# Second layer norm's tail moved onto PSUM operands, with the vector/pool shift split changed, one weight split delayed, and filler matmuls at launch and between layers

A Trainium2 kernel in raw Bass, reviewed for correctness before it was run.

## The reference

~~~python
import math
import jax, jax.numpy as jnp
from jax import lax
import numpy as np
D_MODEL = 1024
BATCH = 1
SEQ = 256
DEPTH = 2
DEC_BATCH = 8
DEC_SEQ = 8
PAST_LEN = 2048
PAGE_SIZE = 128
BRANCH_W = D_MODEL // 2
H_A = 4
DH_A = BRANCH_W // H_A
H_B = 4
DH_B = BRANCH_W // H_B
H_C = 4
DH_C = BRANCH_W // H_C
W_D = BRANCH_W
CONV_W = 3
N_BRANCH = 4
D_FF = 4 * D_MODEL
CHUNK = 64
ROPE_BASE = 10000.0
LN_EPS = 1e-5
NEG_BIG = -1e30
GATE_CLAMP = 1.0 - 1e-6
ALPHA = (2 * DEPTH) ** 0.25
BETA = (8 * DEPTH) ** -0.25
SPLIT_SIZES = (BRANCH_W,) * 4 + (H_A, H_A) + (BRANCH_W,) * 4 + (BRANCH_W,) * 4 + (BRANCH_W,) * 3
P_IN = 15 * BRANCH_W + 2 * H_A
kernel_name = 'hybrid_mlstm_ret_hgrn2_conv_step'
def _split_cols(z):
    parts, off = [], 0
    for s in SPLIT_SIZES:
        parts.append(z[..., off:off + s])
        off += s
    return parts
def _layer_norm(x, g, b):
    xf = x.astype(jnp.float32)
    mu = jnp.mean(xf, -1, keepdims=True)
    xc = xf - mu
    var = jnp.mean(jnp.square(xc), -1, keepdims=True)
    return xc * lax.rsqrt(var + LN_EPS) * g + b
def _head_rms(h, w):
    hn = h * lax.rsqrt(jnp.mean(jnp.square(h), -1, keepdims=True) + LN_EPS)
    return hn.reshape(h.shape[:2] + (-1,)) * w
def _head_ln(h, w):
    hc = h - jnp.mean(h, -1, keepdims=True)
    hn = hc * lax.rsqrt(jnp.mean(jnp.square(hc), -1, keepdims=True) + LN_EPS)
    return hn.reshape(h.shape[:2] + (-1,)) * w
def _rope(x, pos):
    half = x.shape[-1] // 2
    inv = ROPE_BASE ** (-jnp.arange(half, dtype=jnp.float32) / half)
    ang = pos[:, None] * inv[None, :]
    cos = jnp.cos(ang)[None, :, None, :]
    sin = jnp.sin(ang)[None, :, None, :]
    x1, x2 = x[..., :half], x[..., half:]
    return jnp.concatenate([x1 * cos - x2 * sin, x1 * sin + x2 * cos], -1)
def _to_chunks(a, c):
    b, t = a.shape[:2]
    return jnp.moveaxis(a.reshape((b, t // c, c) + a.shape[2:]), 1, 0)
def _from_chunks(a):
    nc, b, c = a.shape[:3]
    return jnp.moveaxis(a, 0, 1).reshape((b, nc * c) + a.shape[3:])
def _mlstm_chunked(q, k, v, ig, lf, C0, n0, m0):
    c = math.gcd(q.shape[1], CHUNK)
    xs = tuple(_to_chunks(a, c) for a in (q, k, v, ig, lf))
    causal = jnp.tril(jnp.ones((c, c), bool))
    def step(carry, inp):
        C, n, m = carry
        qc, kc, vc, ic, fc = inp
        b = jnp.swapaxes(jnp.cumsum(fc, axis=1), 1, 2)
        ic = jnp.swapaxes(ic, 1, 2)
        a = b + m[..., None]
        D = b[..., :, None] - b[..., None, :] + ic[..., None, :]
        D = jnp.where(causal, D, NEG_BIG)
        m_t = jnp.maximum(a, jnp.max(D, -1))
        w_inter = jnp.exp(a - m_t)
        s = jnp.einsum('bthd,bshd->bhts', qc, kc) * jnp.exp(D - m_t[..., None])
        num = (jnp.einsum('bhts,bshd->bthd', s, vc)
               + jnp.einsum('bthk,bhkv->bthv', qc, C) * jnp.swapaxes(w_inter, 1, 2)[..., None])
        den = jnp.sum(s, -1) + jnp.einsum('bthk,bhk->bht', qc, n) * w_inter
        den = jnp.swapaxes(jnp.maximum(jnp.abs(den), jnp.exp(-m_t)), 1, 2)
        h = num / den[..., None]
        bL = b[..., -1]
        g_last = bL[..., None] - b + ic
        m_new = jnp.maximum(bL + m, jnp.max(g_last, -1))
        w_s = jnp.exp(g_last - m_new[..., None])
        dec = jnp.exp(bL + m - m_new)
        C_new = dec[..., None, None] * C + jnp.einsum('bhs,bshk,bshv->bhkv', w_s, kc, vc)
        n_new = dec[..., None] * n + jnp.einsum('bhs,bshk->bhk', w_s, kc)
        return (C_new, n_new, m_new), h
    (C, n, m), hs = lax.scan(step, (C0, n0, m0), xs)
    return _from_chunks(hs), C, n, m
def _retention_chunked(q, k, v, log_gamma, S0):
    c = math.gcd(q.shape[1], CHUNK)
    xs = tuple(_to_chunks(a, c) for a in (q, k, v))
    idx = jnp.arange(c, dtype=jnp.float32)
    rel = idx[:, None] - idx[None, :]
    dec = jnp.where(rel >= 0, jnp.exp(log_gamma[:, None, None] * jnp.maximum(rel, 0.0)), 0.0)
    inter = jnp.swapaxes(jnp.exp(log_gamma[:, None] * (idx + 1.0)[None, :]), 0, 1)[None, :, :, None]
    to_end = jnp.exp(log_gamma[:, None] * (c - 1.0 - idx)[None, :])
    chunk_dec = jnp.exp(log_gamma * c)[None, :, None, None]
    def step(S, inp):
        qc, kc, vc = inp
        s = jnp.einsum('bthd,bshd->bhts', qc, kc) * dec
        o = jnp.einsum('bhts,bshv->bthv', s, vc) + jnp.einsum('bthk,bhkv->bthv', qc, S) * inter
        S_new = chunk_dec * S + jnp.einsum('hs,bshk,bshv->bhkv', to_end, kc, vc)
        return S_new, o
    S, os_ = lax.scan(step, S0, xs)
    return _from_chunks(os_), S
def _gla_chunked(q, k, v, g, S0):
    c = math.gcd(q.shape[1], CHUNK)
    xs = tuple(_to_chunks(a, c) for a in (q, k, v, g))
    causal = jnp.tril(jnp.ones((c, c), bool))[None, :, :, None, None]
    def step(S, inp):
        qc, kc, vc, gc = inp
        Bc = jnp.cumsum(gc, axis=1)
        diff = jnp.where(causal, Bc[:, :, None] - Bc[:, None, :], 0.0)
        wdec = jnp.where(causal, jnp.exp(diff), 0.0)
        A = jnp.einsum('bthk,bshk,btshk->bhts', qc, kc, wdec)
        o = jnp.einsum('bhts,bshv->bthv', A, vc) + jnp.einsum('bthk,bhkv->bthv', qc * jnp.exp(Bc), S)
        BL = Bc[:, -1]
        S_new = jnp.exp(BL)[..., None] * S + jnp.einsum('bshk,bshv->bhkv', kc * jnp.exp(BL[:, None] - Bc), vc)
        return S_new, o
    S, os_ = lax.scan(step, S0, xs)
    return _from_chunks(os_), S
def _short_conv(u, buf, w):
    t = u.shape[1]
    full = jnp.concatenate([buf.astype(u.dtype), u], axis=1)
    y = full[:, 0:t] * w[0]
    for j in range(1, CONV_W):
        y = y + full[:, j:j + t] * w[j]
    return y, full[:, -(CONV_W - 1):]
def _layer(x, pos, st, p, lb):
    (w_in, b_gate_a, norm_a, norm_b, norm_c, conv_w, w_branch, w_gate, b_gate,
     w_out, ln1_g, ln1_b, ln2_g, ln2_b, w_up, w_down) = p
    C0, n0, m0, Sr0, Sh0, buf0 = st
    f32 = jnp.float32
    bsz, t, _ = x.shape
    z = jnp.einsum('btd,dp->btp', x, w_in).astype(f32)
    (q_a, k_a, v_a, o_a, i_a, f_a, q_b, k_b, v_b, g_b,
     q_c, f_c, i_c, g_c, x_d, bg_d, cg_d) = _split_cols(z)
    heads = lambda a, h: a.reshape(bsz, t, h, -1)
    ig = i_a + b_gate_a[:H_A]
    lf = jax.nn.log_sigmoid(f_a + b_gate_a[H_A:])
    hA, C1, n1, m1 = _mlstm_chunked(heads(q_a, H_A), heads(k_a, H_A) * DH_A ** -0.5, heads(v_a, H_A),
                                    ig, lf, C0, n0, m0)
    yA = jax.nn.sigmoid(o_a) * _head_rms(hA, norm_a)
    log_gamma = jnp.log(1.0 - 2.0 ** (-5.0 - jnp.arange(H_B, dtype=f32)))
    qb = _rope(heads(q_b, H_B), pos)
    kb = _rope(heads(k_b, H_B), pos) * DH_B ** -0.5
    hB, Sr1 = _retention_chunked(qb, kb, heads(v_b, H_B), log_gamma, Sr0)
    yB = jax.nn.silu(g_b) * _head_ln(hB, norm_b)
    lbh = lb.reshape(H_C, DH_C)
    fc = heads(f_c, H_C)
    kc = (1.0 - lbh) * jax.nn.sigmoid(-fc)
    log_f = jnp.log1p(-jnp.minimum(kc, GATE_CLAMP))
    hC, Sh1 = _gla_chunked(jax.nn.silu(heads(q_c, H_C)), kc, heads(i_c, H_C), log_f, Sh0)
    yC = jax.nn.silu(g_c) * _head_rms(hC, norm_c)
    yconv, buf1 = _short_conv(cg_d * x_d, buf0, conv_w)
    yD = bg_d * yconv
    branches = jnp.stack([yA, yB, yC, yD], axis=2)
    proj = jnp.einsum('btnw,nwd->btnd', branches, w_branch)
    gates = jax.nn.sigmoid(jnp.einsum('btd,de->bte', x, w_gate) + b_gate).reshape(bsz, t, N_BRANCH, D_MODEL)
    mix = jnp.einsum('btd,de->bte', jnp.sum(gates * proj, axis=2), w_out)
    h = _layer_norm(ALPHA * x + mix, ln1_g, ln1_b)
    ff = jnp.einsum('btf,fd->btd', jnp.square(jax.nn.relu(jnp.einsum('btd,df->btf', h, w_up))), w_down)
    out = _layer_norm(ALPHA * h + ff, ln2_g, ln2_b).astype(x.dtype)
    return out, (C1, n1, m1, Sr1, Sh1, buf1)
def _trunk(x, pos, states, params, lb_all):
    outs = ([], [], [], [], [], [])
    for l in range(DEPTH):
        x, new = _layer(x, pos, tuple(s[l] for s in states), tuple(p[l] for p in params), lb_all[l])
        for lst, s in zip(outs, new):
            lst.append(s)
    return x, tuple(jnp.stack(lst) for lst in outs)
def setup_inputs(seed: int = 0) -> dict:
    key = jax.random.key(seed)
    ks = jax.random.split(key, 32)
    f32 = jnp.float32
    nrm = lambda k, s: jax.random.normal(k, s, f32)
    return {
        'x_prompt': nrm(ks[0], (BATCH, SEQ, D_MODEL)),
        'x_sample': nrm(ks[1], (DEC_BATCH, DEC_SEQ, D_MODEL)),
        'state_mlstm_C': 0.5 * nrm(ks[2], (DEPTH, DEC_BATCH, H_A, DH_A, DH_A)),
        'state_mlstm_n': 0.5 * nrm(ks[3], (DEPTH, DEC_BATCH, H_A, DH_A)),
        'state_mlstm_m': 2.0 + nrm(ks[4], (DEPTH, DEC_BATCH, H_A)),
        'state_ret': nrm(ks[5], (DEPTH, DEC_BATCH, H_B, DH_B, DH_B)),
        'state_hgrn': 0.5 * nrm(ks[6], (DEPTH, DEC_BATCH, H_C, DH_C, DH_C)),
        'state_conv': nrm(ks[7], (DEPTH, DEC_BATCH, CONV_W - 1, W_D)),
        'w_in': nrm(ks[8], (DEPTH, D_MODEL, P_IN)) * D_MODEL ** -0.5,
        'b_mlstm_gate': jnp.concatenate([0.1 * nrm(ks[9], (DEPTH, H_A)),
                                         jnp.linspace(3.0, 6.0, H_A, dtype=f32)[None, :] + 0.1 * nrm(ks[10], (DEPTH, H_A))], axis=-1),
        'norm_a': 1.0 + 0.05 * nrm(ks[11], (DEPTH, BRANCH_W)),
        'norm_b': 1.0 + 0.05 * nrm(ks[12], (DEPTH, BRANCH_W)),
        'norm_c': 1.0 + 0.05 * nrm(ks[13], (DEPTH, BRANCH_W)),
        'lb_c': 0.5 * nrm(ks[14], (DEPTH, H_C * DH_C)),
        'conv_w': nrm(ks[15], (DEPTH, CONV_W, W_D)) * CONV_W ** -0.5,
        'w_branch': nrm(ks[16], (DEPTH, N_BRANCH, BRANCH_W, D_MODEL)) * (BRANCH_W ** -0.5 * BETA),
        'w_gate': nrm(ks[17], (DEPTH, D_MODEL, N_BRANCH * D_MODEL)) * D_MODEL ** -0.5,
        'b_gate': 0.1 * nrm(ks[18], (DEPTH, N_BRANCH * D_MODEL)),
        'w_out': nrm(ks[19], (DEPTH, D_MODEL, D_MODEL)) * (D_MODEL ** -0.5 * BETA),
        'ln1_g': 1.0 + 0.05 * nrm(ks[20], (DEPTH, D_MODEL)),
        'ln1_b': 0.02 * nrm(ks[21], (DEPTH, D_MODEL)),
        'ln2_g': 1.0 + 0.05 * nrm(ks[22], (DEPTH, D_MODEL)),
        'ln2_b': 0.02 * nrm(ks[23], (DEPTH, D_MODEL)),
        'w_up': nrm(ks[24], (DEPTH, D_MODEL, D_FF)) * D_MODEL ** -0.5,
        'w_down': nrm(ks[25], (DEPTH, D_FF, D_MODEL)) * (D_FF ** -0.5 * BETA),
    }
def reference(x_prompt, x_sample, state_mlstm_C, state_mlstm_n, state_mlstm_m, state_ret, state_hgrn,
              state_conv, w_in, b_mlstm_gate, norm_a, norm_b, norm_c, lb_c, conv_w, w_branch, w_gate,
              b_gate, w_out, ln1_g, ln1_b, ln2_g, ln2_b, w_up, w_down):
    f32 = jnp.float32
    params = (w_in, b_mlstm_gate, norm_a, norm_b, norm_c, conv_w, w_branch, w_gate, b_gate,
              w_out, ln1_g, ln1_b, ln2_g, ln2_b, w_up, w_down)
    lb_sm = jax.nn.softmax(lb_c.astype(f32), axis=0)
    lb_all = jnp.cumsum(lb_sm, axis=0) - lb_sm[0]
    bp, tp = x_prompt.shape[:2]
    init = (jnp.zeros((DEPTH, bp, H_A, DH_A, DH_A), f32), jnp.zeros((DEPTH, bp, H_A, DH_A), f32),
            jnp.zeros((DEPTH, bp, H_A), f32), jnp.zeros((DEPTH, bp, H_B, DH_B, DH_B), f32),
            jnp.zeros((DEPTH, bp, H_C, DH_C, DH_C), f32), jnp.zeros((DEPTH, bp, CONV_W - 1, W_D), f32))
    pos_p = jnp.arange(tp, dtype=f32)
    y_prompt, p_states = _trunk(x_prompt, pos_p, init, params, lb_all)
    p_mlstm_C, p_mlstm_n, p_mlstm_m, p_ret, p_hgrn, p_conv = p_states
    ts = x_sample.shape[1]
    pos_s = PAST_LEN + jnp.arange(ts, dtype=f32)
    carried = (state_mlstm_C.astype(f32), state_mlstm_n.astype(f32), state_mlstm_m.astype(f32),
               state_ret.astype(f32), state_hgrn.astype(f32), state_conv.astype(f32))
    y_sample, s_states = _trunk(x_sample, pos_s, carried, params, lb_all)
    s_mlstm_C, s_mlstm_n, s_mlstm_m, s_ret, s_hgrn, s_conv = s_states
    return (y_prompt, y_sample, p_mlstm_C, p_mlstm_n, p_mlstm_m, p_ret, p_hgrn, p_conv,
            s_mlstm_C, s_mlstm_n, s_mlstm_m, s_ret, s_hgrn, s_conv)
_drawn_inputs = setup_inputs
def setup_inputs(seed=0):
    import zlib
    import numpy as np
    out = dict(_drawn_inputs(seed))
    spreads = {}
    factors = {'norm_a': 8.0, 'norm_b': 8.0, 'norm_c': 8.0, 'b_gate': 7.052}
    for name, (base, spread) in spreads.items():
        noise = np.random.default_rng([zlib.crc32(name.encode()), seed]).standard_normal(out[name].shape)
        drawn = base * np.exp(spread * noise) if base else spread * noise
        out[name] = __import__('jax').numpy.asarray(drawn.astype(out[name].dtype))
    for name, factor in factors.items():
        out[name] = (out[name] * factor).astype(out[name].dtype)
    return out
~~~

## The kernel before

This version passed the check below.

Parts that the change does not touch are left out, as marked.

~~~python
from contextlib import ExitStack
import concourse.bass as bass
from concourse import mybir
ALU = mybir.AluOpType
ACT = mybir.ActivationFunctionType
F32 = mybir.dt.float32
F32R = mybir.dt.float32r
BF16 = mybir.dt.bfloat16
U32 = mybir.dt.uint32
P = 128
DEPTH, SEQ, NB, DS = 2, 256, 8, 8
NS = NB * DS
NQ = 32 // DS
T = SEQ + NS
H = 4
DM = 1024
KD = DM // P
KF = 4 * KD
ALPHA = (2 * DEPTH) ** 0.25
KSCALE = float(P) ** -0.5
EPS = 1e-5
CLAMP = 1.0 - 1e-6
NEG = -1e30
SP4 = 448
TILES = ((0, P), (P, P), (SEQ, NS))
RING = 3
PARTS = 4
BANKS = 3
LEVELS = (4, 8, 16, 32, 64)
PN, PCW, PBG, PLN, PLB = 0, 12, 24, 56, 88
NPAR = 92
# ... lines 32 to 40 left out
CONST_AT, NCONST = const_layout()
NCON = CONST_AT["sel"][0]
SPLIT = 32
# ... lines 44 to 63 left out
SLOTS = slots_of_layer()
NSLOT = len(SLOTS)
IN_COL = {"ifA": 2048, "qA": 0, "kA": 512, "vA": 1024, "oA": 1536, "qB": 2056, "kB": 2568, "vB": 3080, "gB": 3592,
          "qC": 4104, "fC": 4616, "vC": 5128, "gC": 5640, "xD": 6152, "bD": 6664, "cD": 7176}
BRANCH = {"A": 0, "B": 1, "C": 2, "D": 3}
Y_PAIR = {"C": 0, "A": 1, "B": 0, "D": 1}
MIXERS = "CAB"
# ... lines 71 to 96 left out
LTILES = tiles_of_layer()
NTILE = len(LTILES)
# ... lines 99 to 104 left out
BEFORE = "before"
PHASES = {
# ... lines 107 to 129 left out
COST = {"c_log": 1, "c_first": 1, "c_level": 2, "c_last": 4, "a_gate": 1, "a_cum": 1, "a_row": 2, "a_exp": 1,
# ... lines 131 to 166 left out
SCHEDULE = schedule_of_layer()
# ... lines 168 to 199 left out
PHASE_TABLE, PHASES_PER_LAYER = phase_counts()
# ... lines 201 to 223 left out
TILE_SLOT = slot_of_tile()
def ends_norm(i):
    return {("out", KD - 1, 0): 0, ("down", KD - 1, 3): 1}.get(SLOTS[i])
def norm_input(i):
    kind, a, b = SLOTS[i]
    if kind == "out":
        return a, 0
    return (a, 1) if kind == "down" and b == 3 else (None, None)
def paired(i):
    return i == 1 or SLOTS[i] in (("out", 1, 0), ("up", 1, 0))
def added_before(q):
    return (2 * KD - 1) * (q // 2) + KD * (q % 2)
def totals_before(q):
    return (2 * KD - 5) * (q // 2) + (KD - 2) * (q % 2)
HALF = KD // 2
TG = T + 2
SHIFT_DVE = 3
HEADS_PER_LAYER = 3 * H
def trunk(nc, w, x, cst, par, ifb, st, n0, m0, cb, y_out, sp_out, ss_out, n_out, m_out, c_out):
    with ExitStack() as ctx:
        def sb(name, shape, dt=F32, where=ctx):
            return where.enter_context(nc.sbuf_tensor(name, shape, dt))
        def sem(name):
            return ctx.enter_context(nc.semaphore(name))
        xh = sb("xh", [P, KD, TG], F32R)
        xl = sb("xl", [P, KD, TG], F32R)
        raw = sb("raw", [P, RING, KD, P])
        whi = sb("whi", [P, RING, KD, P], F32R)
        wlo = sb("wlo", [P, RING, KD, P], F32R)
        with ExitStack() as early:
            zc = sb("zc", [P, 4, H, T], F32, early)
# ... lines 255 to 307 left out
        gps = [ctx.enter_context(nc.psum_tensor(f"gps{i}", [P, 512], F32)) for i in range(BANKS)]
        xp = [ctx.enter_context(nc.psum_tensor(f"xp{i}", [P, 512], F32)) for i in range(5)]
# ... lines 310 to 314 left out
        top = kt[0:H, :, :].rearrange("p a c -> p (a c)")
        first_in, const_in, small_in = sem("first_in"), sem("const_in"), sem("small_in")
        x_in = [sem(f"x_in{i}") for i in range(KD // 2)]
        raw_in = [sem(f"raw_in{i}") for i in range(RING)]
        lo_done, slot_done = sem("lo_done"), sem("slot_done")
        hi_done = {"act": sem("hi_done_act"), "dve": sem("hi_done_dve")}
        tile_free = {"act": sem("tile_free_act"), "dve": sem("tile_free_dve")}
        act_part = sem("act_part")
        dve_part = sem("dve_part")
        mix_done = {e: sem(f"mix_done_{e}") for e in ("pe", "act", "dve")}
        setup_dve, setup_act, setup_lb, setup_pool = sem("setup_dve"), sem("setup_act"), sem("setup_lb"), sem("setup_pool")
        x_hi, x_lo = sem("x_hi"), sem("x_lo")
        pad_zero = sem("pad_zero")
        dve_chain, act_chain = sem("dve_chain"), sem("act_chain")
        gate_ready = sem("gate_ready")
        ln_half, ln_sqsum = sem("ln_half"), sem("ln_sqsum")
        ln_pair, ln_total, ln_added = sem("ln_pair"), sem("ln_total"), sem("ln_added")
        ln_block, ln_seen = sem("ln_block"), sem("ln_seen")
        up_fixed = sem("up_fixed")
        ln_mean, ln_shift, ln_shifted = sem("ln_mean"), sem("ln_shift"), sem("ln_shifted")
        ln_var, ln_rstd, ln_scaled, y_ready = sem("ln_var"), sem("ln_rstd"), sem("ln_scaled"), sem("y_ready")
        s_out, small_out, y_sent = sem("s_out"), sem("small_out"), sem("y_sent")
        s_in = [sem("s_in0"), sem("s_in1")]
        block = ctx.enter_context(nc.Block())
        def q_of(n, h):
# ... lines 340 to 354 left out
            return ap[:, :, SEQ:T].rearrange("p h (b t) -> p h b t", t=DS)
        def sample_u(h):
            return ud[:, h, SEQ + 2:SEQ + 2 + NB * (DS + 2)].rearrange("p (b t) -> p b t", t=DS + 2)
        def follow(eng, layer, waits):
            for e, count in waits:
                count = layer * PHASES_PER_LAYER[e] + max(count, 0)
                if count:
                    eng.wait_ge(mix_done[e], count)
        def around(m):
            return xp[3 + m % 2][:, 0:T]
        def scaled_square(m):
            return xp[1 + m % 2][:, 0:T]
        total = kt[:, :, :].rearrange("p a c -> p (a c)")[:, 0:T]
        squares_sum = ee[:, 0:T]
        def gain_of(layer, which, m):
            return prm[:, layer, PLN + 16 * which + m:PLN + 16 * which + m + 1]
        def bias_of(layer, which, m):
            return prm[:, layer, PLN + 16 * which + 8 + m:PLN + 16 * which + 9 + m]
        def settled(eng, layer, stage, n, h):
            last = last_tile_of(stage, n, h)
            if last is None:
                return
            n = layer * NTILE + last + 1
            for e in ("act", "dve"):
                if freed(e, n):
                    eng.wait_ge(tile_free[e], freed(e, n))
        @block.sync
        def _(sp):
            sp.dma_start(raw[:, 0, :, :], w[0, 0]).then_inc(raw_in[0], 16)
            for i in range(KD // 2):
                sp.dma_start(mix[:, 2 * i:2 * i + 2, :], x[:, 2 * i:2 * i + 2, :]).then_inc(x_in[i], 16)
            for c in range(1, RING):
                sp.dma_start(raw[:, c, :, :], w[0, c]).then_inc(raw_in[c], 16)
            sp.dma_start(ident, cst[:, 0:P]).then_inc(first_in, 16)
            sp.dma_start(prm[:, :, :], par).then_inc(first_in, 16)
            for layer in range(DEPTH):
                for i in range(NSLOT):
                    c = layer * NSLOT + i + RING
                    if c < DEPTH * NSLOT:
                        sp.wait_ge(lo_done, c - RING + 1)
                        sp.dma_start(raw[:, c % RING, :, :], w[c // NSLOT, c % NSLOT]).then_inc(raw_in[c % RING], 16)
                    if layer == 0 and 1 <= i < 1 + PARTS:
                        part = slice(P + (i - 1) * (NCON - P) // PARTS, P + i * (NCON - P) // PARTS)
# ... lines 398 to 420 left out
                            sp.wait_ge(s_out, 32 * (j - 1))
                            sp.dma_start(s0[:, j % 2, :, :],
                                         st[j // HEADS_PER_LAYER, j % HEADS_PER_LAYER]).then_inc(s_in[j % 2], 16)
            for m in range(KD):
                sp.wait_ge(y_ready, m + 1)
                sp.dma_start(y_out[:, m, :], mix[:, m, :]).then_inc(y_sent, 16)
            sp.wait_ge(y_sent, 16 * KD)
            sp.wait_ge(s_out, 32 * DEPTH * HEADS_PER_LAYER)
            sp.wait_ge(small_out, 16 * 3 * DEPTH)
        @block.gpsimd
        def _(pool):
            nc.gpsimd.memset(ones[:, 0, :], 1.0)
            nc.gpsimd.memset(ones[:, 1, :], 1.0 / P)
            nc.gpsimd.memset(pt[:, :, :], 0.0)
            nc.gpsimd.memset(qw[:, :, :], 0.0)
            nc.gpsimd.memset(capr[:, :].bitcast(F32), 0.0)
            nc.gpsimd.memset(topr[:, :].bitcast(F32), 0.0)
            nc.gpsimd.memset(iff[:, :, :], 0.0).then_inc(setup_pool, 1)
            def zero_pads():
                nc.gpsimd.memset(vc[:, :, 2, :], 0.0).then_inc(pad_zero, 1)
                nc.gpsimd.memset(va[:, :, 2, :], 0.0).then_inc(pad_zero, 1)
            zero_pads()
            def shift(q):
                pool.wait_ge(ln_shift, 2 * q + 2)
                pool.wait_ge(ln_seen, KD * (q + 1))
                for m in range(SHIFT_DVE, KD):
                    nc.gpsimd.tensor_tensor(mix[:, m, :], mix[:, m, :], sq[:, :], ALU.add).then_inc(ln_shifted, 1)
            for c in range(DEPTH * NSLOT):
                if c >= RING and ends_norm((c - RING) % NSLOT) == 1:
                    shift(2 * ((c - RING) // NSLOT) + 1)
                    pool.wait_ge(slot_done, c - c % NSLOT)
                    zero_pads()
                pool.wait_ge(hi_done[hi_engine(c)], rounded(hi_engine(c), c + 1))
                nc.gpsimd.tensor_tensor(wlo[:, c % RING, :, :], raw[:, c % RING, :, :],
                                        whi[:, c % RING, :, :].bitcast(F32), ALU.subtract).then_inc(lo_done, 1)
            shift(2 * DEPTH - 1)
        @block.scalar
        def _(act):
            nc.scalar.preload_act_table_set("natural_log_exp_and_others")
            chain = [0]
            def link(ins):
                chain[0] += 1
                ins.then_inc(act_chain, 1)
                act.wait_ge(act_chain, chain[0])
            def split_hi(c):
                if c >= DEPTH * NSLOT or hi_engine(c) != "act":
                    return
                act.wait_ge(raw_in[c % RING], 16 * (c // RING + 1))
                if c >= RING:
                    act.wait_ge(slot_done, c - RING + 1)
                nc.scalar.activation(whi[:, c % RING, :, :], raw[:, c % RING, :, :],
                                     ACT.Copy).then_inc(hi_done["act"], 1)
            def evict(layer, i):
# ... lines 474 to 478 left out
                if kind in ("br", "out", "down") or a == "xD":
                    return
                act.wait_ge(slot_done, layer * NSLOT + TILE_SLOT[i] + 1)
                free = tile_free["act"]
                if kind == "vt":
                    act.wait_ge(pad_zero, 2 * (layer + 1))
                    v = va if a == "vA" else vc
                    nc.scalar.activation(v[:, b, 0:2, :], bank[:, 0:2 * P].rearrange("p (a c) -> p a c", a=2), ACT.Copy)
                    nc.scalar.activation(v[0:NS, b, 2, :], bank[0:NS, 2 * P:3 * P], ACT.Copy).then_inc(free, 1)
                elif kind == "up":
                    act.wait_ge(up_fixed, KF * layer + a + 1)
                    nc.scalar.activation(t, ps, ACT.Relu, bias=zg[:, g % BANKS, 1:2]).then_inc(act_part, 1)
                elif sigmoids(LTILES[i]):
                    if g >= BANKS and gates_before(g - BANKS + 1):
                        act.wait_ge(gate_ready, gates_before(g - BANKS + 1))
                    if kind == "gate":
                        j = KD * BRANCH[a] + b
# ... lines 496 to 498 left out
                    link(nc.scalar.activation(t, t, ACT.Exp, scale=-1.0))
                    nc.scalar.activation(t, t, ACT.Ln, bias=1.0).then_inc(act_part, 1)
                elif a[0] == "v":
                    nc.scalar.activation(vf[:, b % 2, :], ps, ACT.Copy).then_inc(free, 1)
                elif a == "ifA":
                    nc.scalar.activation(iff_fm[:, :], bank[0:2 * H, 0:T], ACT.Identity,
                                         bias=bif[:, layer:layer + 1]).then_inc(free, 1)
                elif a in ("qA", "kA", "qB", "kB"):
                    dst = (q_of if a[0] == "q" else k_of)(a[1], b)
                    nc.scalar.activation(dst, ps, ACT.Copy, scale=KSCALE if a[0] == "k" else 1.0).then_inc(free, 1)
                else:
                    nc.scalar.activation(bd[:, b, :], ps, ACT.Copy).then_inc(free, 1)
            def evict_second(layer, i):
# ... lines 512 to 516 left out
                if kind == "gate":
                    act.wait_ge(tile_free["dve"], freed("dve", g + 1))
                    nc.scalar.activation(gt[:, b % 4, :], t, ACT.Exp).then_inc(gate_ready, 1)
                    return
                seconds[0] += 1
                act.wait_ge(dve_part, seconds[0])
                if a == "oA":
                    nc.scalar.activation(za[:, 2, b, :], t, ACT.Exp).then_inc(tile_free["act"], 1)
                elif a == "fC":
                    nc.scalar.activation(gps[g % BANKS][:, 0:T], t, ACT.Exp, scale=-1.0).then_inc(act_part, 1)
                else:
                    nc.scalar.activation(t, t, ACT.Exp).then_inc(act_part, 1)
            def phase(stage, n, h, k, layer, done):
                if stage == "c_log":
# ... lines 531 to 572 left out
            def see_block(layer, which, m):
# ... lines 574 to 576 left out
                else:
                    i = LTILES.index(("down", m, 3) if which else ("out", m, 0))
                    act.wait_ge(tile_free["dve"], freed("dve", layer * NTILE + i + 1))
                if which == 0:
                    nc.scalar.activation(xh[:, m, 0:T], around(m), ACT.Copy, scale=gain_of(layer, 0, m))
                if which and m == KD - 1:
                    nc.scalar.activation(tt[:, 0, :], mix[:, m, :], ACT.Square).then_inc(ln_seen, 1)
                    return
                if m > 1:
                    act.wait_ge(ln_added, added_before(q) + m - 1)
                nc.scalar.activation(scaled_square(m), around(m), ACT.Square)
                nc.scalar.activation(mix[:, m, :], around(m), ACT.Copy).then_inc(ln_seen, 1)
            def statistics(layer, which):
                q = 2 * layer + which
                act.wait_ge(ln_mean, q + 1)
                nc.scalar.activation(hh[:, :], xp[0][:, 0:T], ACT.Square, scale=1.0 / KD).then_inc(ln_shift, 1)
                nc.scalar.activation(sq[:, :], xp[0][:, 0:T], ACT.Copy, scale=-1.0 / KD).then_inc(ln_shift, 1)
                act.wait_ge(ln_var, q + 1)
                link(nc.scalar.activation(rs[:, :], rs[:, :], ACT.Ln, bias=eps[:, 0:1]))
                nc.scalar.activation(rs[:, :], rs[:, :], ACT.Exp, scale=-0.5).then_inc(ln_rstd, 1)
            def normalize(layer):
                for m in range(KD):
                    act.wait_ge(ln_scaled, KD * layer + m + 1)
                    if layer == DEPTH - 1:
                        nc.scalar.activation(mix[:, m, :], mix[:, m, :], ACT.Identity,
                                             bias=bias_of(layer, 1, m)).then_inc(y_ready, 1)
                    else:
                        nc.scalar.activation(xh[:, m, 0:T], mix[:, m, :], ACT.Identity,
                                             bias=bias_of(layer, 1, m)).then_inc(x_hi, 1)
            split_hi(0)
            for k in range(KD):
                act.wait_ge(x_in[k // 2], 16)
                nc.scalar.activation(xh[:, k, 0:T], mix[:, k, :], ACT.Copy).then_inc(x_hi, 1)
            split_hi(1)
            split_hi(2)
            seconds = [0]
            for layer in range(DEPTH):
                tile = 0
                for item, rows in zip(SCHEDULE, PHASE_TABLE):
                    if item[0] == "slot":
                        slot_i = item[1]
                        earlier = range(tile - tiles_in(slot_i - 1) if slot_i else 0, tile)
                        if not crossed(slot_i):
                            for i in earlier:
                                evict_second(layer, i)
                        split_hi(layer * NSLOT + slot_i + RING)
                        for _ in range(tiles_in(item[1])):
                            evict(layer, tile)
                            tile += 1
                        if crossed(slot_i):
                            for i in earlier:
                                evict_second(layer, i)
                        if layer == 0 and slot_i == H - 1:
                            act.wait_ge(setup_lb, 1)
                            nc.scalar.activation(oml[:, 1, :], oml[:, 0, :], ACT.Exp).then_inc(setup_act, 1)
                            act.wait_ge(setup_dve, 1)
                        if layer == 0 and slot_i == 3 * H - 1:
                            act.wait_ge(setup_dve, 2)
                        m, which = norm_input(slot_i)
                        if m is not None and m > 1:
                            for j in range(3) if m == 2 else (m,):
# ... lines 638 to 651 left out
        def _(dve):
            V = nc.vector
            chain = [0]
            def link(ins):
                chain[0] += 1
                ins.then_inc(dve_chain, 1)
                dve.wait_ge(dve_chain, chain[0])
            for k in range(KD):
                dve.wait_ge(x_hi, k + 1)
                V.tensor_tensor(xl[:, k, 0:T], mix[:, k, :], xh[:, k, 0:T].bitcast(F32), ALU.subtract).then_inc(x_lo, 1)
            dve.wait_ge(first_in, 32)
            V.tensor_copy(idb[:, :], ident)
# ... lines 664 to 669 left out
            dve.wait_ge(setup_dve, 1)
            def split_hi(c):
                if c >= DEPTH * NSLOT or hi_engine(c) != "dve":
                    return
                dve.wait_ge(raw_in[c % RING], 16 * (c // RING + 1))
                dve.wait_ge(slot_done, c - RING + 1) if c >= RING else None
                V.tensor_copy(whi[:, c % RING, :, :], raw[:, c % RING, :, :]).then_inc(hi_done["dve"], 1)
            def evict_second(layer, i):
                kind, a, b = LTILES[i]
# ... lines 679 to 692 left out
            def evict(layer, i):
# ... lines 694 to 703 left out
                if kind == "up":
                    dve.wait_ge(slot_done, layer * NSLOT + TILE_SLOT[i] + 1)
                    link(V.tensor_copy(zg[:, g % BANKS, :], gps[g % BANKS][:, T:TG]))
                    link(V.scalar_tensor_tensor(out=ps, in0=sq[:, :], scalar=zg[:, g % BANKS, 0:1], in1=ps,
                                                op0=ALU.mult, op1=ALU.add))
                    if a == 0:
                        dve.wait_ge(ln_rstd, 2 * layer + 1)
                    V.tensor_tensor(ps, ps, rs[:, :], ALU.mult).then_inc(up_fixed, 1)
                if kind == "br" or a == "xD":
                    dve.wait_ge(slot_done, layer * NSLOT + TILE_SLOT[i] + 1)
                else:
                    act_parts[0] += 1
                    dve.wait_ge(act_part, act_parts[0])
                if kind == "up":
                    link(V.scalar_tensor_tensor(out=ps, in0=ps, scalar=zg[:, g % BANKS, 1:2], in1=t,
                                                op0=ALU.add, op1=ALU.mult))
                    link(V.tensor_copy(ah[:, a, :], ps))
                    V.tensor_tensor(al[:, a, :], ps, ah[:, a, :].bitcast(F32), ALU.subtract).then_inc(free, 1)
                elif kind == "gate":
                    j = KD * BRANCH[a] + b
                    link(V.tensor_scalar(ps, ps, prm[:, layer, PBG + j:PBG + j + 1], 0.0, ALU.add, ALU.min))
                    V.tensor_tensor(t, ps, t, ALU.subtract).then_inc(free, 1)
                elif kind == "br":
                    if a == "C":
                        V.tensor_tensor(mix[:, b, :], ps, gt[:, b % 4, :], ALU.mult).then_inc(free, 1)
                        return
                    link(V.tensor_tensor(ps, ps, gt[:, b % 4, :], ALU.mult))
                    if a != "B":
                        V.tensor_tensor(mix[:, b, :], ps, mix[:, b, :], ALU.add).then_inc(free, 1)
                        return
                    link(V.tensor_tensor(ps, ps, mix[:, b, :], ALU.add))
                    link(V.tensor_copy(ah[:, b, :], ps))
                    V.tensor_tensor(al[:, b, :], ps, ah[:, b, :].bitcast(F32), ALU.subtract).then_inc(free, 1)
                elif a == "xD":
                    V.memset(ud[:, b, 0:2], 0.0)
# ... lines 739 to 938 left out
            def evict_block(layer, which, m, i, ps):
# ... lines 940 to 953 left out
                if which and m > 1:
                    link(V.tensor_tensor(mine, mine, hh[:, :], ALU.subtract))
                dve.wait_ge(slot_done, layer * NSLOT + TILE_SLOT[i] + 1)
                if not which:
                    link(V.scalar_tensor_tensor(out=ps, in0=xh[:, m, 0:T].bitcast(F32), scalar=ALPHA, in1=ps,
# ... lines 959 to 970 left out
                if m == 1:
                    V.tensor_tensor(hh[:, :], mix[:, 0, :], ps, ALU.add).then_inc(ln_pair, 1)
                    V.tensor_copy(mine, ps).then_inc(free, 1)
                if m == 2:
# ... lines 975 to 983 left out
                if m > 1 and which and m < KD - 1 or not which and m == KD - 1:
                    dve.wait_ge(free, freed("dve", layer * NTILE + i + 1))
                    finish_block(layer, which, m)
            def center_pair(layer, which):
# ... lines 988 to 993 left out
            def finish_block(layer, which, j):
                q = 2 * layer + which
                dve.wait_ge(ln_seen, KD * q + j + 1)
                if which == 0:
                    V.scalar_tensor_tensor(out=xl[:, j, 0:T], in0=around(j), scalar=gain_of(layer, 0, j),
                                           in1=xh[:, j, 0:T].bitcast(F32), op0=ALU.mult, op1=ALU.subtract).then_inc(x_lo, 1)
                if j == 2:
                    V.tensor_copy(total, around(j)).then_inc(ln_total, 1)
                elif j > 2:
                    dve.wait_ge(ln_total, totals_before(q) + j - 2)
                    V.tensor_tensor(total, total, around(j), ALU.add).then_inc(ln_total, 1)
                if j == 0:
                    V.tensor_copy(squares_sum, scaled_square(j)).then_inc(ln_added, 1)
                else:
                    dve.wait_ge(ln_added, added_before(q) + j)
                    V.tensor_tensor(squares_sum, squares_sum, scaled_square(j), ALU.add).then_inc(ln_added, 1)
            def statistics(layer, which):
                q = 2 * layer + which
                dve.wait_ge(ln_shift, 2 * (q + 1))
                dve.wait_ge(ln_sqsum, q + 1)
                V.scalar_tensor_tensor(out=rs[:, :], in0=xp[1][:, 0:T], scalar=1.0 / DM, in1=hh[:, :],
                                       op0=ALU.mult, op1=ALU.subtract).then_inc(ln_var, 1)
            def normalize(layer):
                for m in range(SHIFT_DVE):
                    last = V.tensor_tensor(mix[:, m, :], mix[:, m, :], sq[:, :], ALU.add)
                link(last)
                dve.wait_ge(ln_rstd, 2 * layer + 2)
                for m in range(KD):
                    if m >= SHIFT_DVE:
                        dve.wait_ge(ln_shifted, (KD - SHIFT_DVE) * layer + m - SHIFT_DVE + 1)
                    V.scalar_tensor_tensor(out=mix[:, m, :], in0=mix[:, m, :], scalar=gain_of(layer, 1, m), in1=rs[:, :],
                                           op0=ALU.mult, op1=ALU.mult).then_inc(ln_scaled, 1)
                    if m and layer < DEPTH - 1:
                        low_part(layer, m - 1)
                if layer < DEPTH - 1:
                    low_part(layer, KD - 1)
            def low_part(layer, m):
                dve.wait_ge(x_hi, KD * (layer + 1) + m + 1)
                V.scalar_tensor_tensor(out=xl[:, m, 0:T], in0=mix[:, m, :], scalar=bias_of(layer, 1, m),
                                       in1=xh[:, m, 0:T].bitcast(F32), op0=ALU.add, op1=ALU.subtract).then_inc(x_lo, 1)
            act_parts = [0]
            dve.wait_ge(setup_pool, 1)
            for layer in range(DEPTH):
                tile = 0
                for item, rows in zip(SCHEDULE, PHASE_TABLE):
                    if item[0] == "slot":
                        slot_i = item[1]
                        earlier = range(tile - tiles_in(slot_i - 1) if slot_i else 0, tile)
                        if not crossed(slot_i):
                            for i in earlier:
                                evict_second(layer, i)
                        split_hi(layer * NSLOT + slot_i + RING)
                        for _ in range(tiles_in(item[1])):
# ... lines 1047 to 1050 left out
                            if LTILES[tile][0] == "br":
                                gate = LTILES.index(("gate", *LTILES[tile][1:]))
                                dve.wait_ge(gate_ready, gates_before(layer * NTILE + gate + 1))
                            evict(layer, tile)
                            tile += 1
# ... lines 1056 to 1083 left out
        def _(pe):
            M = nc.tensor.matmul
# ... lines 1086 to 1089 left out
            def tile_bank(layer, i):
                g = layer * NTILE + i
                if g >= BANKS:
                    e = frees(LTILES[(g - BANKS) % NTILE])
                    pe.wait_ge(tile_free[e], freed(e, g - BANKS + 1))
                return gps[g % BANKS]
            def pair(layer, i, tile):
# ... lines 1097 to 1101 left out
                for k0 in range(0, KD, step):
                    if SLOTS[i][0] == "up" and k0 == KD - 2:
                        block_sums(layer)
                    for j in range(2):
# ... lines 1106 to 1108 left out
                        for k in range(k0, k0 + step):
                            if SLOTS[i][0] == "out":
                                summed = LTILES.index(("br", "B", k))
                                pe.wait_ge(tile_free["dve"], freed("dve", layer * NTILE + summed + 1))
                                xhi, xlo = ah[:, k, :], al[:, k, :]
                            else:
                                pe.wait_ge(x_lo, KD * (2 * layer + (i > 1)) + k + 1)
                                xhi, xlo = xh[:, k, 0:width], xl[:, k, 0:width]
                            last = dense(out[j], hi[:, k, :], lo[:, k, :], xhi, xlo, k == 0, k == KD - 1)
# ... lines 1118 to 1122 left out
            def turn_values(layer, i, tile):
                bank = tile_bank(layer, tile + 1)
                if layer == 0 and i == 1:
                    pe.wait_ge(first_in, 32)
                pe.wait_ge(tile_free["act"], freed("act", layer * NTILE + tile))
                return turn(bank, vf[:, SLOTS[i - 1][2] % 2, :])
            def slot(layer, i, tile):
# ... lines 1130 to 1149 left out
                for k in range(KD):
                    if (kind, a, k) == ("out", 2, 5) or (kind, a, b, k) == ("down", 2, 0, 5):
                        pair_mean(layer, int(kind == "down"))
                    if kind == "down":
                        f = KD * b + k
                        if a == 0:
                            up = LTILES.index(("up", f, 0))
                            pe.wait_ge(tile_free["dve"], freed("dve", layer * NTILE + up + 1))
                        xhi, xlo = ah[:, f, :], al[:, f, :]
                        first, end = f == 0, f == KF - 1
# ... lines 1160 to 1162 left out
                    else:
                        if layer == 0 and i == 0:
                            pe.wait_ge(x_lo, k + 1)
                        xhi, xlo = xh[:, k, 0:width], xl[:, k, 0:width]
                        first, end = k == 0, k == KD - 1
# ... lines 1168 to 1171 left out
            def pair_mean(layer, which):
                pe.wait_ge(ln_pair, 2 * layer + which + 1)
                M(xp[0][:, 0:T], ones[:, 1, :], hh[:, :], start=True, stop=True).then_inc(ln_half, 1)
            def block_sums(layer):
                q = 2 * layer
                pe.wait_ge(ln_total, totals_before(q + 1))
                M(xp[0][:, 0:T], ones[:, 1, :], total, start=True, stop=True).then_inc(ln_mean, 1)
                pe.wait_ge(ln_added, added_before(q + 1))
                M(xp[1][:, 0:T], ones[:, 0, :], squares_sum, start=True, stop=True).then_inc(ln_sqsum, 1)
            def last_sums(layer):
                q = 2 * layer + 1
                pe.wait_ge(ln_total, totals_before(q + 1))
                M(xp[0][:, 0:T], ones[:, 1, :], total, start=True, stop=False)
                pe.wait_ge(ln_added, added_before(q + 1))
                M(xp[1][:, 0:T], ones[:, 0, :], squares_sum, start=True, stop=False)
                pe.wait_ge(tile_free["dve"], freed("dve", layer * NTILE + LTILES.index(("down", KD - 1, 3)) + 1))
                M(xp[0][:, 0:T], ones[:, 1, :], mix[:, KD - 1, :], start=False, stop=True).then_inc(ln_mean, 1)
                pe.wait_ge(ln_seen, KD * (q + 1))
                M(xp[1][:, 0:T], ones[:, 0, :], tt[:, 0, :], start=False, stop=True).then_inc(ln_sqsum, 1)
            def turn(out_bank, src):
                for i, (lo, n) in enumerate(TILES):
                    last = nc.tensor.transpose(out_bank[0:n, i * P:(i + 1) * P], src[:, lo:lo + n], ident)
                return last
            def scores(bank, n, h):
                q, k = q_of(n, h), k_of(n, h)
                M(bank[:, 0:256], k[:, 0:P], q[:, 0:SEQ], start=True, stop=False, skip_group_check=True)
                M(bank[:, 256:384], k[:, P:SEQ], q[:, P:SEQ], start=False, stop=False, skip_group_check=True)
                return M(bank[0:NS, 384:SP4], k[:, SEQ:T], q[:, SEQ:T], start=False, stop=True, skip_group_check=True)
            def weigh(bank, lhs, h):
                M(bank[:, 0:256], lhs(0), pt[:, h, 0:256], start=True, stop=False, skip_group_check=True)
                M(bank[:, P:SEQ], lhs(1), pt[:, h, 256:384], start=False, stop=False, skip_group_check=True)
                return M(bank[:, SEQ:T], lhs(2), pt[:, h, 384:SP4], start=False, stop=False, skip_group_check=True)
            def read_states(j, h):
                for r in range(2):
# ... lines 1206 to 1215 left out
            def phase(stage, n, h, k, layer, rows, done):
# ... lines 1217 to 1275 left out
                elif stage == "fin":
                    for i in range(2):
                        width = P + 1 if n == "A" else P
                        v = v_of(n, h, i) if n == "C" else vw[:, i, 0:width]
                        M(xp[0][:, 0:width], kt[:, i, :], v, start=i == 0, stop=False, skip_group_check=True)
                    if n == "A":
                        M(xp[0][:, P + 1:P + 1 + NB], kt[0:NS, 2, :], ee[0:NS, 384 + DS - 1:SP4:DS], start=False,
                          stop=True, skip_group_check=True)
                    for j in range(0, NQ, 2):
                        for i in range(2):
                            rows = slice(32 * i, 32 * (i + 1))
                            M(xp[1 + i][:, j * P:(j + 2) * P], kt[rows, 2, :], vm[rows, j:j + 2, :], start=True,
                              stop=True, tile_position=(32 * i, 0), skip_group_check=True)
                    done(M(xp[4][:, 0:T], ones[:, 0, :], sq[:, :], start=True, stop=True))
            stages = 0
            for layer in range(DEPTH):
                tile = 0
                for item, rows in zip(SCHEDULE, PHASE_TABLE):
                    if item[0] == "slot":
                        slot_i = i = item[1]
                        kind, a, b = SLOTS[i]
                        if paired(i) and (layer or i > 1):
                            pair(layer, i, tile)
                        elif not (i + 1 < NSLOT and paired(i + 1)) or layer == 0 and i == 0:
                            slot(layer, i, tile)
                        tile += tiles_in(i)
                        if ends_norm(i) == 1:
                            last_sums(layer)
                        continue
                    for k, (engine, before, _) in enumerate(rows):
                        if engine != "pe":
                            continue
                        if stages == 0:
                            pe.wait_ge(setup_pool, 1)
                            pe.wait_ge(setup_dve, 2)
                        stages += 1
                        follow(pe, layer, before)
                        if k == 0:
                            settled(pe, layer, *item[1:])
                        phase(*item[1:], k, layer, rows, lambda ins: ins.then_inc(mix_done["pe"], 1))
def constants():
# ... lines 1317 to 1320 left out
    c = np.zeros((P, NCONST + SP4), np.float32)
    def put(name, value, rows=P):
        off, n = CONST_AT[name]
        c[:rows, off:off + n] = np.asarray(value).reshape(rows, n)
# ... lines 1325 to 1363 left out
def kernel(x_prompt, x_sample, state_mlstm_C, state_mlstm_n, state_mlstm_m, state_ret, state_hgrn, state_conv,
# ... lines 1365 to 1406 left out
    for name, v in (("w", w), ("x", x), ("cst", constants()), ("par", par), ("ifb", ifb), ("st", st), ("n0", n0),
# ... lines 1408 to 1410 left out
        args.append(nc.dram_tensor("in_" + name, v.shape, F32, kind="ExternalInput").ap())
    outs = {"y": (P, KD, T), "sp": (DEPTH, HEADS_PER_LAYER, P, P), "ss": (DEPTH, HEADS_PER_LAYER, P, NB, P),
            "n": (DEPTH, P, H, 1 + NB), "m": (DEPTH, H, 1 + NB), "c": (DEPTH, P, H, 1 + NB, 2)}
    for name, shape in outs.items():
        args.append(nc.dram_tensor("out_" + name, shape, F32, kind="ExternalOutput").ap())
# ... lines 1416 to 1429 left out
~~~

## The change

The change shortens the serial tail of the second layer norm. The vector engine subtracts the mean straight from `xp[0]`, the reciprocal deviation stays in PSUM as `inverse`, and scaled blocks pass to the scalar engine through three rotating PSUM banks, `spread(m)`. The split of one weight tile moves behind the first normalized blocks so that it leaves the critical path. Discarded matmuls at launch and between the layers keep the tensor engine's clock from dropping while it waits.

~~~diff
--- before.py
+++ after.py
@@ -236,9 +236,12 @@
 def totals_before(q):
     return (2 * KD - 5) * (q // 2) + (KD - 2) * (q % 2)
 HALF = KD // 2
 TG = T + 2
-SHIFT_DVE = 3
+SHIFT_DVE = 5
+SPREADS = 3
+EARLY_SHIFTS = 3
+WEIGHTS_BEHIND = 2
 HEADS_PER_LAYER = 3 * H
 def trunk(nc, w, x, cst, par, ifb, st, n0, m0, cb, y_out, sp_out, ss_out, n_out, m_out, c_out):
     with ExitStack() as ctx:
         def sb(name, shape, dt=F32, where=ctx):
@@ -323,9 +326,9 @@
         dve_part = sem("dve_part")
         mix_done = {e: sem(f"mix_done_{e}") for e in ("pe", "act", "dve")}
         setup_dve, setup_act, setup_lb, setup_pool = sem("setup_dve"), sem("setup_act"), sem("setup_lb"), sem("setup_pool")
         x_hi, x_lo = sem("x_hi"), sem("x_lo")
-        pad_zero = sem("pad_zero")
+        pad_zero, ones_ready = sem("pad_zero"), sem("ones_ready")
         dve_chain, act_chain = sem("dve_chain"), sem("act_chain")
         gate_ready = sem("gate_ready")
         ln_half, ln_sqsum = sem("ln_half"), sem("ln_sqsum")
         ln_pair, ln_total, ln_added = sem("ln_pair"), sem("ln_total"), sem("ln_added")
@@ -363,8 +366,11 @@
         def around(m):
             return xp[3 + m % 2][:, 0:T]
         def scaled_square(m):
             return xp[1 + m % 2][:, 0:T]
+        def spread(m):
+            return xp[(3, 4, 1)[m % SPREADS]][:, 0:T]
+        inverse = xp[2][:, 0:T]
         total = kt[:, :, :].rearrange("p a c -> p (a c)")[:, 0:T]
         squares_sum = ee[:, 0:T]
         def gain_of(layer, which, m):
             return prm[:, layer, PLN + 16 * which + m:PLN + 16 * which + m + 1]
@@ -429,9 +435,9 @@
             sp.wait_ge(small_out, 16 * 3 * DEPTH)
         @block.gpsimd
         def _(pool):
             nc.gpsimd.memset(ones[:, 0, :], 1.0)
-            nc.gpsimd.memset(ones[:, 1, :], 1.0 / P)
+            nc.gpsimd.memset(ones[:, 1, :], 1.0 / P).then_inc(ones_ready, 1)
             nc.gpsimd.memset(pt[:, :, :], 0.0)
             nc.gpsimd.memset(qw[:, :, :], 0.0)
             nc.gpsimd.memset(capr[:, :].bitcast(F32), 0.0)
             nc.gpsimd.memset(topr[:, :].bitcast(F32), 0.0)
@@ -592,18 +598,20 @@
                 nc.scalar.activation(hh[:, :], xp[0][:, 0:T], ACT.Square, scale=1.0 / KD).then_inc(ln_shift, 1)
                 nc.scalar.activation(sq[:, :], xp[0][:, 0:T], ACT.Copy, scale=-1.0 / KD).then_inc(ln_shift, 1)
                 act.wait_ge(ln_var, q + 1)
                 link(nc.scalar.activation(rs[:, :], rs[:, :], ACT.Ln, bias=eps[:, 0:1]))
-                nc.scalar.activation(rs[:, :], rs[:, :], ACT.Exp, scale=-0.5).then_inc(ln_rstd, 1)
+                nc.scalar.activation(inverse if which else rs[:, :], rs[:, :], ACT.Exp, scale=-0.5).then_inc(ln_rstd, 1)
             def normalize(layer):
                 for m in range(KD):
                     act.wait_ge(ln_scaled, KD * layer + m + 1)
                     if layer == DEPTH - 1:
-                        nc.scalar.activation(mix[:, m, :], mix[:, m, :], ACT.Identity,
+                        nc.scalar.activation(mix[:, m, :], spread(m), ACT.Identity,
                                              bias=bias_of(layer, 1, m)).then_inc(y_ready, 1)
-                    else:
-                        nc.scalar.activation(xh[:, m, 0:T], mix[:, m, :], ACT.Identity,
-                                             bias=bias_of(layer, 1, m)).then_inc(x_hi, 1)
+                        continue
+                    nc.scalar.activation(xh[:, m, 0:T], spread(m), ACT.Identity,
+                                         bias=bias_of(layer, 1, m)).then_inc(x_hi, 1)
+                    if m == WEIGHTS_BEHIND:
+                        split_hi(layer * NSLOT + NSLOT - 1 + RING)
             split_hi(0)
             for k in range(KD):
                 act.wait_ge(x_in[k // 2], 16)
                 nc.scalar.activation(xh[:, k, 0:T], mix[:, k, :], ACT.Copy).then_inc(x_hi, 1)
@@ -618,9 +626,10 @@
                         earlier = range(tile - tiles_in(slot_i - 1) if slot_i else 0, tile)
                         if not crossed(slot_i):
                             for i in earlier:
                                 evict_second(layer, i)
-                        split_hi(layer * NSLOT + slot_i + RING)
+                        if ends_norm(slot_i) != 1:
+                            split_hi(layer * NSLOT + slot_i + RING)
                         for _ in range(tiles_in(item[1])):
                             evict(layer, tile)
                             tile += 1
                         if crossed(slot_i):
@@ -1008,29 +1017,44 @@
                     dve.wait_ge(ln_added, added_before(q) + j)
                     V.tensor_tensor(squares_sum, squares_sum, scaled_square(j), ALU.add).then_inc(ln_added, 1)
             def statistics(layer, which):
                 q = 2 * layer + which
-                dve.wait_ge(ln_shift, 2 * (q + 1))
+                dve.wait_ge(ln_shift, 2 * q + (1 if which else 2))
                 dve.wait_ge(ln_sqsum, q + 1)
                 V.scalar_tensor_tensor(out=rs[:, :], in0=xp[1][:, 0:T], scalar=1.0 / DM, in1=hh[:, :],
                                        op0=ALU.mult, op1=ALU.subtract).then_inc(ln_var, 1)
             def normalize(layer):
-                for m in range(SHIFT_DVE):
-                    last = V.tensor_tensor(mix[:, m, :], mix[:, m, :], sq[:, :], ALU.add)
-                link(last)
+                shifted_at = {}
+                def shift(m):
+                    chain[0] += 1
+                    shifted_at[m] = chain[0]
+                    V.scalar_tensor_tensor(out=mix[:, m, :], in0=xp[0][:, 0:T], scalar=-1.0 / KD, in1=mix[:, m, :],
+                                           op0=ALU.mult, op1=ALU.add).then_inc(dve_chain, 1)
+                dve.wait_ge(ln_shift, 2 * (2 * layer + 2))
+                for m in range(EARLY_SHIFTS):
+                    shift(m)
                 dve.wait_ge(ln_rstd, 2 * layer + 2)
                 for m in range(KD):
                     if m >= SHIFT_DVE:
                         dve.wait_ge(ln_shifted, (KD - SHIFT_DVE) * layer + m - SHIFT_DVE + 1)
-                    V.scalar_tensor_tensor(out=mix[:, m, :], in0=mix[:, m, :], scalar=gain_of(layer, 1, m), in1=rs[:, :],
+                    else:
+                        dve.wait_ge(dve_chain, shifted_at[m])
+                    if m >= SPREADS:
+                        if layer == DEPTH - 1:
+                            dve.wait_ge(y_ready, m - SPREADS + 1)
+                        else:
+                            dve.wait_ge(x_lo, 2 * KD * (layer + 1) + m - SPREADS + 1)
+                    V.scalar_tensor_tensor(out=spread(m), in0=inverse, scalar=gain_of(layer, 1, m), in1=mix[:, m, :],
                                            op0=ALU.mult, op1=ALU.mult).then_inc(ln_scaled, 1)
                     if m and layer < DEPTH - 1:
                         low_part(layer, m - 1)
+                    if m and m + EARLY_SHIFTS - 1 < SHIFT_DVE:
+                        shift(m + EARLY_SHIFTS - 1)
                 if layer < DEPTH - 1:
                     low_part(layer, KD - 1)
             def low_part(layer, m):
                 dve.wait_ge(x_hi, KD * (layer + 1) + m + 1)
-                V.scalar_tensor_tensor(out=xl[:, m, 0:T], in0=mix[:, m, :], scalar=bias_of(layer, 1, m),
+                V.scalar_tensor_tensor(out=xl[:, m, 0:T], in0=spread(m), scalar=bias_of(layer, 1, m),
                                        in1=xh[:, m, 0:T].bitcast(F32), op0=ALU.add, op1=ALU.subtract).then_inc(x_lo, 1)
             act_parts = [0]
             dve.wait_ge(setup_pool, 1)
             for layer in range(DEPTH):
@@ -1187,8 +1211,23 @@
                 pe.wait_ge(tile_free["dve"], freed("dve", layer * NTILE + LTILES.index(("down", KD - 1, 3)) + 1))
                 M(xp[0][:, 0:T], ones[:, 1, :], mix[:, KD - 1, :], start=False, stop=True).then_inc(ln_mean, 1)
                 pe.wait_ge(ln_seen, KD * (q + 1))
                 M(xp[1][:, 0:T], ones[:, 0, :], tt[:, 0, :], start=False, stop=True).then_inc(ln_sqsum, 1)
+            def keep_warm_at_launch():
+                pe.wait_ge(ones_ready, 1)
+                for count, released in ((8, 1), (4, 5)):
+                    for _ in range(count):
+                        M(xp[4][:, 0:P], ones[:, 0, :], ones[:, 1, :], start=True, stop=True)
+                    pe.wait_ge(x_hi, released)
+            def keep_warm(layer):
+                bank = gps[((layer + 1) * NTILE - 1) % BANKS]
+                q = 2 * layer + 1
+                for count, signal, value in ((4, ln_var, q + 1), (5, ln_rstd, q + 1), (3, ln_scaled, KD * layer + 1),
+                                             (3, x_hi, KD * (layer + 1) + 1), (2, None, 0)):
+                    for _ in range(count):
+                        M(bank[:, 0:T], ah[:, KF - 1, 0:P], al[:, KF - 1, :], start=True, stop=True)
+                    if signal is not None:
+                        pe.wait_ge(signal, value)
             def turn(out_bank, src):
                 for i, (lo, n) in enumerate(TILES):
                     last = nc.tensor.transpose(out_bank[0:n, i * P:(i + 1) * P], src[:, lo:lo + n], ident)
                 return last
@@ -1287,8 +1326,9 @@
                             M(xp[1 + i][:, j * P:(j + 2) * P], kt[rows, 2, :], vm[rows, j:j + 2, :], start=True,
                               stop=True, tile_position=(32 * i, 0), skip_group_check=True)
                     done(M(xp[4][:, 0:T], ones[:, 0, :], sq[:, :], start=True, stop=True))
             stages = 0
+            keep_warm_at_launch()
             for layer in range(DEPTH):
                 tile = 0
                 for item, rows in zip(SCHEDULE, PHASE_TABLE):
                     if item[0] == "slot":
@@ -1300,8 +1340,10 @@
                             slot(layer, i, tile)
                         tile += tiles_in(i)
                         if ends_norm(i) == 1:
                             last_sums(layer)
+                            if layer < DEPTH - 1:
+                                keep_warm(layer)
                         continue
                     for k, (engine, before, _) in enumerate(rows):
                         if engine != "pe":
                             continue
~~~

## The check

The check is the build for the chip, then a run in the instruction-level simulator with its race detector on. The run must end, and the outputs must be finite and agree with the reference within bounds. The ways it can end:

A. it passes
B. a data race: two accesses to the same memory (SBUF, PSUM or DRAM) that nothing orders, a PSUM bank conflict among them
C. a semaphore race: a wait that different increments can meet, or an increment or clear that is not ordered with a wait and can change what the wait sees
D. deadlock or hang: instructions wait on each other for ever, whether the build finds the cycle, the simulator stops, or the run times out
E. NaN or inf turns up in an output or on the way
F. wrong values: finite, but they differ from the reference by more than the check allows
G. a read of memory that was never written or still holds another tile's data, or an access out of bounds
H. the build refuses the kernel: no space, an operand or instruction that the hardware rules do not allow, or a check of the builder such as low-precision accumulation
I. the chip stops the program with an error

## The review, before the run

**PSUM banks in the norm tail.**
- `xp[0]`: PE's last write raises `ln_mean`, then ACT reads it twice. DVE's new reads follow `dve.wait_ge(ln_shift, 2 * (2 * layer + 2))`, so both ACT reads are over.
- The shorter statistics wait, `2 * q + 1`, covers only `hh`. That is all DVE needs there. ACT's second read is in `xp[0]` while DVE reads `xp[1]`, which is another bank.
- `xp[2]`: `inverse` is written after `ln_var`, when DVE has finished with `scaled_square(5)`. DVE reads it after `ln_rstd`.
- `spread` uses `xp[3]`, `xp[4]`, `xp[1]`. The old `around` and `scaled_square` readers are closed by `ln_seen` and `ln_sqsum`.
- Ring reuse, layer 0: block 3 waits for `x_lo` of 16+1. `low_part(0)` supplies it in trip 1, after `x_hi` showed that ACT had read the block.
- Ring reuse, last layer: `y_ready` of `m - 2` is ACT's read of block `m - 3`.
- Neighbouring blocks never share a bank, so ACT and DVE do not collide.
- PE reuses these banks in layer 1 only after `pair` has waited for `x_lo` up to 24, behind `low_part(7)`.

**Shift counts.**
- DVE takes blocks 0–2 early, then 3 and 4 in trips 1 and 2. `shifted_at` is set before each wait on it.
- Pool does `range(5, 8)`, three per norm, and the DVE wait is `3 * layer + m - 4`. These agree.
- The `dve_chain` numbers stay in program order, so a later `link` still matches.

**Delayed split.**
- `ends_norm(...) == 1` is the last slot, as Pool's `c - c % NSLOT` also implies. In the last layer the skipped call would have returned anyway.
- In layer 0 the split is of `c = NSLOT + 2`. It needs `slot_done` of `NSLOT`, already reached.
- Pool does its norm shift before waiting for that split, so there is no cycle. ACT still splits in rising `c`.

**Filler matmuls.**
- At launch, `ones_ready` sits on the second memset and Pool runs both in order. The `x_hi` waits of 1 and 5 need only ACT and input DMAs.
- `xp[4]` has no other user before the first slot. Later users follow `slot_done`.
- Between layers, `last_sums` has waited for the last tile's `tile_free`, so its gps bank is idle. Tile `NTILE + 2` reuses the bank on PE itself.
- The waits `ln_var` 2, `ln_rstd` 2, `ln_scaled` 1 and `x_hi` 9 are all reached without PE.

**Operand rules.** Each new DVE instruction has one PSUM tensor input, as the Trainium skill's "PSUM — Partial Sum Buffer" requires. All PSUM writes are fp32. Widths are 128 and 320 columns, within a bank.

**Numerics.** Subtracting `xp[0] / KD` is the same mean. `(inverse * gain) * mix` only reorders rounding. `rs` after the second norm has no remaining reader in the shown code.

**Least trust.** `keep_warm` reads `ah[:, KF - 1, 0:P]` and `al[:, KF - 1, :]` after the layer's last `slot_done`. Pool's `zero_pads` for the next layer runs after that same `slot_done` and is not ordered with these reads.

The pads are cleared again every layer, which suggests that `va` and `vc` share addresses with late buffers through the `early` stack. If a pad covered the last block of `ah` or `al`, this would be a race.

The windows are small. With `ah` then `al` at the base of `zc`, they are bytes 39680–40192 and 80640–81920. Each pad is about 512 bytes per head. `zc` alone fills blocks 0–15 of `ah`, and a four-part `za` would fill the rest, putting the values in early `al`. A three-part `za` followed directly by the values would overlap. The allocation lines are not shown, so this stays open. A layer-1 DMA into a shared buffer is a smaller version of the same doubt.

Every other suspicion is closed by a wait.

A 71%, B 18%, C 2%, D 3%, E 1%, F 2%, G 1%, H 2%, I 0%.

Forecast: A.

## The result

The version passed the check. It also gave the right result on a Trainium2 chip.

## Which parts matter

Each of these was run through the same check:

- the change without its part at lines 1191 to 1304 (from `def turn(out_bank, src):`) of the kernel before: passed the check

## Why

The pass, and the right result on a Trainium2 chip, fit orderings that can be read in the code.

**`spread(m)`, three PSUM banks in rotation.** Block `m` reuses the bank of block `m - 3`.
- In the last layer DVE first waits `dve.wait_ge(y_ready, m - SPREADS + 1)`. For block 3 that is 1, so ACT has read block 0. One lower would be 0, and DVE could overwrite the bank while ACT reads it (not run).
- In layer 0 the wait is `x_lo` of `2 * KD * (layer + 1) + m - SPREADS + 1`, which is 17 for block 3. `x_lo` stands at 16 after the first norm (8 at launch, 8 from `finish_block`). `low_part(0)`, issued in trip 1, makes 17, having itself waited for `x_hi` 9, ACT's read of block 0. Trip 7 waits for 21, which `low_part(4)` of trip 5 supplies.

**Earlier contents of those banks.** PE waits for `ln_added`, `ln_total` and `ln_seen` in `last_sums`. DVE's `ln_var` follows `ln_sqsum`, and ACT writes `inverse` after `ln_var`. So the readers of `scaled_square` and `around` are finished before `xp[2]`, `xp[3]`, `xp[4]` and `xp[1]` are written again.

**`xp[0]` read by DVE.** DVE's shifts follow `dve.wait_ge(ln_shift, 2 * (2 * layer + 2))`, after both ACT reads. The shorter wait in `statistics` covers only `hh`, and DVE then reads `xp[1]`. Using the shorter count before the shifts would let ACT and DVE read bank `xp[0]` together (not run).

**Shift split.** DVE takes blocks 0 to 4: three early, then 3 and 4 in trips 1 and 2. Pool's `range(SHIFT_DVE, KD)` gives three increments per norm. DVE waits for 1, 2, 3 in layer 0 and 4, 5, 6 in layer 1.

**Delayed weight split.** It concerns `c = NSLOT + 2`. The guard in the slot loop and the call at `WEIGHTS_BEHIND` give exactly one split. Without the later call, if ACT owns that tile, the `hi_done` count would stay one short: Pool's wait would hang, or be met by the split of a later tile while this tile's `whi` was never written (not run). Pool runs `shift` before that wait, so DVE gets `ln_shifted` regardless. In the last layer the skipped call would have returned at once.

**Fillers.** The layer's `keep_warm` stands after `last_sums(layer)`, whose sums feed `ln_var`. In front of it, PE would wait on its own later work (not run). The guard `if layer < DEPTH - 1` matters too: in the last layer the `x_hi` wait would be 17, while `x_hi` ends at 16 because that layer raises `y_ready` instead (not run). The filler results land in a bank whose last tile `last_sums` has waited to see freed, and in `xp[4]` before its first use in the shown code.

The run without the part at lines 1191 to 1304, where the fillers are defined and called, also passed. The fillers are therefore not needed for a right result, and the rest stands by itself.

**Numerics.** The mean is the same `xp[0] / KD`. The final product only changes the order of factors.

**Not settled.** The allocation lines are left out, so whether `va` and `vc` share bytes with late buffers is unknown. The passing run with fillers shows that the detector reported no conflict between `zero_pads` and the filler reads of `ah` and `al`. No run shows whether the change is faster.

## On a chip

The chip run gave the right result, so correctness is confirmed for that run only. The Trainium skill's "PSUM — Partial Sum Buffer" says reads near the edge of a bank collision can be wrong without any error, so the separation of the rotating banks rests on the waits in the code. Whether the fillers keep the tensor clock up is a timing question that nothing shown answers.

## The review in hindsight

The forecast was right. The deciding step was the count of the rotating banks: "block 3 waits for `x_lo` of 16+1" for layer 0, and "`y_ready` of `m - 2` is ACT's read of block `m - 3`" for the last layer. Those two counts close the reuse that the change newly introduces. The review also checked that all four filler waits can be met without PE, and that the delayed split makes no cycle with Pool.

It gave the least trust to the filler reads of `ah` and `al` against Pool's `zero_pads`, and put 18% on a race. The missing ordering it described is real: nothing in the shown code orders those two. Whether they touch the same bytes depends on lines left out, and the byte windows worked out there rest on a supposed layout. The run with the detector reported no conflict.

One omission, harmless here: the review did not say that the `layer < DEPTH - 1` guard is what keeps the `x_hi` wait reachable.

## What to carry to other kernels

When intermediate results move into a small ring of PSUM banks, count for each consumer which block a reuse wait proves finished, and do it separately for every layer that signals through a different semaphore. When work is delayed, confirm that it still happens exactly once and that no engine waits for it before doing what it depends on. For filler instructions, check what they read and write, and that every wait between them can be met by engines that do not need the filler engine to go on.
